# A change to a kernel

A Trainium2 kernel in raw Bass. Each change is traced through the code before it is run; then its result is given, and at the end why.

## The inputs

From the reference program:

~~~python
D_MODEL = 1024
BATCH = 1
SEQ = 512
DEPTH = 1
DEC_BATCH = 1
DEC_SEQ = 32
PAST_LEN = 128
CHUNK = 64
QBLOCK = 128
EPS = 1e-6
NEG_INF = -1e30
A_HEADS = 8
A_HEAD_DIM = 64
A_WIDTH = A_HEADS * A_HEAD_DIM
DECAY_LORA = 64
AAA_LORA = 64
GATE_LORA = 160
A_COLS = 3 * A_WIDTH + DECAY_LORA + AAA_LORA + GATE_LORA
GN_EPS = 64e-5
SPLIT_A = (A_WIDTH, 2 * A_WIDTH, 3 * A_WIDTH, 3 * A_WIDTH + DECAY_LORA,
           3 * A_WIDTH + DECAY_LORA + AAA_LORA)
B_HEADS = 4
B_HEAD_DIM = 64
B_VDIM = 2 * B_HEAD_DIM
B_QK_WIDTH = B_HEADS * 2 * B_HEAD_DIM
B_V_WIDTH = B_HEADS * B_VDIM
B_COLS = 2 * B_QK_WIDTH + B_V_WIDTH
GATE_COLS = 2 * D_MODEL
N_IN = A_COLS + B_COLS + GATE_COLS
SPLIT_IN = (A_COLS, A_COLS + B_QK_WIDTH, A_COLS + 2 * B_QK_WIDTH, A_COLS + B_COLS)
D_FF = ((8 * D_MODEL + 3 * 256 - 1) // (3 * 256)) * 256
kernel_name = 'rwkv7_diffattn_gated_streaming_encoder'
~~~

The reference program's inputs, by name, type and shape:

~~~text
x_prompt: float32 [1, 512, 1024]
x_sample: float32 [1, 32, 1024]
cache_k: float32 [1, 1, 128, 4, 2, 64]
cache_v: float32 [1, 1, 128, 4, 128]
state_wkv: float32 [1, 1, 8, 64, 64]
state_shift: float32 [1, 1, 1, 1824]
norm_mix_pre: float32 [1, 1024]
norm_mix_post: float32 [1, 1024]
norm_ffn_pre: float32 [1, 1024]
norm_ffn_post: float32 [1, 1024]
w_in: float32 [1, 1024, 5408]
b_gate: float32 [1, 2048]
rwkv_mu: float32 [1, 1824]
rwkv_w0: float32 [1, 512]
rwkv_w2: float32 [1, 64, 512]
rwkv_a0: float32 [1, 512]
rwkv_a2: float32 [1, 64, 512]
rwkv_g2: float32 [1, 160, 512]
rwkv_k_k: float32 [1, 512]
rwkv_k_a: float32 [1, 512]
rwkv_r_k: float32 [1, 8, 64]
rwkv_ln_w: float32 [1, 512]
rwkv_ln_b: float32 [1, 512]
diff_lq1: float32 [1, 64]
diff_lk1: float32 [1, 64]
diff_lq2: float32 [1, 64]
diff_lk2: float32 [1, 64]
diff_subln: float32 [1, 128]
w_out_a: float32 [1, 512, 1024]
w_out_b: float32 [1, 512, 1024]
w_o: float32 [1, 1024, 1024]
w_ffn_in: float32 [1, 1024, 5632]
w_ffn_out: float32 [1, 2816, 1024]
~~~

## The kernel

This version passes the check below. Parts that the changes do not touch are left out, as marked.

~~~python
import math
from contextlib import ExitStack
import numpy as np
import concourse.bass as bass
from concourse import mybir
ALU = mybir.AluOpType
ACT = mybir.ActivationFunctionType
AX = mybir.AxisListType
F32 = mybir.dt.float32
F32R = mybir.dt.float32r
P = 128
D = 1024
KT = D // P
SEQ, DEC, PAST = 512, 32, 128
TOK = SEQ + DEC
HALF = TOK // 2
J = TOK + 1
JS = SEQ + 1
CHUNK = 64
NCH = SEQ // CHUNK
EPS = 1e-6
NEG = -1e30
AH, AD = 8, 64
AW = AH * AD
CT = AW // P
GATE_LORA = 160
A_COLS = 3 * AW + 64 + 64 + GATE_LORA
GN_EPS = 64e-5
BH, BD_, BV = 4, 64, 128
BW = BH * BV
N_IN = A_COLS + 3 * BW + 2 * D
D_FF = ((8 * D + 3 * 256 - 1) // (3 * 256)) * 256
FT = D_FF // P
LAM_INIT = 0.8 - 0.6 * math.exp(0.0)
SCALE = BD_ ** -0.5
DECAY = math.exp(-0.5)
LEVELS = [2, 4, 8, 16, 32]
TILES = [(t * P, P) for t in range(SEQ // P)] + [(SEQ, DEC)]
NT = len(TILES)
SAMPLE = NT - 1
NC = 15
CCOL = [min(P * i, A_COLS - P) for i in range(NC)]
CR, CK, CV, CWA, CG, CG2 = 0, 4, 8, 12, 13, 14
G2P = P - 32
PV_SHIFT, PV_MU, PV_W0, PV_A0, PV_KK, PV_KA, PV_RK, PV_LNW, PV_LNB, PV_BG = 0, 15, 30, 34, 38, 42, 46, 50, 54, 58
PV_N = PV_BG + 2 * KT
K_ID, K_SC = 0, P
K_M0 = K_SC + 2 * P
K_LV = K_M0 + P
K_BD = K_LV + len(LEVELS) * 64
K_I64 = K_BD + P
K_SCAN = K_I64 + 64
K_N = K_SCAN + J
# ... lines 54 to 71 left out
DENSE = [("qkv", i) for i in range(12)] + [("c", i) for i in range(NC)]
# ... lines 73 to 76 left out
BLOCK = {d: n for n, d in enumerate(DENSE)}
DOWN_PARTS = [(0, 8), (8, 7), (15, 7)]
UNITS, SEGS = [], []
# ... lines 80 to 91 left out
UNIT_END = {u: max(n for n, s in enumerate(SEGS) if s[0] == u) + 1 for u in range(len(UNITS))}
BLOCK_END = {d: max(n for n, s in enumerate(SEGS) if s[1:] == d) + 1 for d in DENSE}
UNIT_OF = {}
# ... lines 95 to 99 left out
WKV = [(t, g) for t in range(NT) for g in range(2)]
def levels(t):
    return range(len(LEVELS) if t < SAMPLE else len(LEVELS) - 1)
def schedule():
    def dense(kind, i, part=0, parts=1):
        return ("dense", kind, i, part, parts)
    def skew(n, *stages):
        return [(st, i - k) for i in range(n + len(stages) - 1) for k, st in reversed(list(enumerate(stages)))
                if 0 <= i - k < n]
# ... lines 109 to 112 left out
    heads = [(t, h) for t in range(NT) for h in range(BH)]
    s += [("attS", *heads[0]), ("attS", *heads[1])]
    left = 0
    for i, th in enumerate(heads):
        s += pieces[:1] + [("attP", *th)] + pieces[1:2]
        if i + 2 < len(heads):
            s += [("attS", *heads[i + 2])]
        s += pieces[2:3] + [("attO", *th)]
        pieces = pieces[3:]
# ... lines 122 to 129 left out
    for c in range(CT):
        s += [("knorm", c)] + gates[:1]
        gates = gates[1:]
    s += [("krsqrt",)]
    for c in range(CT):
        s += gates[:1] + [("rw1", c)] + gates[1:2] + [("rw2", c)]
        gates = gates[2:]
    s += [("init0",)] + gates
    fill = [dense("outB", i, p, 2) for i in range(8) for p in range(2)]
    for t in range(NT):
        s += [("init",)] if t == SAMPLE else []
        for st in ("tok", "scores", "x0", "gv"):
            s += [("w", st, t, g) for g in range(2)]
        for lv in levels(t):
            for st in ("wm", "wd", "wt"):
                s += [(st, lv, t, g) for g in range(2)]
            s += fill[:1] if lv % 5 else []
            fill = fill[1:] if lv % 5 else fill
        for st in ("wu", "ef", "chain0", "q", "y") + (("chain1",) if t < SAMPLE else ()):
            s += [("w", st, t, g) for g in range(2)]
        if t >= SAMPLE - 1:
            s += [("final", t, g) for g in range(2)]
    assert len(fill) <= 0, len(fill)
    s += [("ymean", c) for c in range(CT)] + [("yvar", c) for c in range(CT)] + [("yfin", c) for c in range(CT)]
    s += [dense("outA", i) for i in range(8)]
    for r, kind in enumerate(("wo", "down")):
        for i in range(8):
            s += [dense(kind, i)] + ([("ztok", r, i - 1)] if i else [])
        s += [("ztok", r, 7)]
        s += skew(NT, "zA0", "zB", "zC") + [("ffn",)] if r == 0 else [("zA1", t) for t in range(NT)]
    return s
SCHEDULE = schedule()
def fills(step):
# ... lines 163 to 179 left out
    if k == "knorm":
        return ["q0", "q1"]
    if k == "rw1":
        return ["w0", "w1", "a0", "a1"]
    if k == "rw2":
        return ["b0", "b1"]
    if k == "init":
        return ["s"]
    if k == "w":
        return {"tok": ["t0", "t1"], "scores": ["b0", "b1", "k0", "k1"], "gv": ["gv"], "x0": ["x"], "wu": ["wu"],
                "ef": ["e0", "e1"] if step[2] < SAMPLE else ["e0"], "chain0": ["c"], "chain1": ["c"],
                "q": ["q"], "y": ["y"]}[step[1]]
    if k in ("wm", "wd", "wt"):
        return [k[1]]
    if k == "final":
        return ["f"]
    if k in ("ymean", "yvar"):
        return ["m0", "m1"]
    if k == "yfin":
        return ["g0", "g1"]
    if k == "ztok":
        return ["z0", "z1"]
    return []
FILL = {}
for _s in SCHEDULE:
    for _f in fills(_s):
        FILL[(_s, _f)] = len(FILL)
def encoder_kernel(nc, i_, o_):
    ctx = ExitStack()
    phase2 = ExitStack()
    region = ExitStack()
    def sb(name, shape, dt=F32, at=ctx):
        return at.enter_context(nc.sbuf_tensor(name, shape, dt))
    def sem(name):
        return ctx.enter_context(nc.semaphore(name))
# ... lines 215 to 233 left out
    C = sb("C", [P, NC, J + 1], at=phase2)
# ... lines 235 to 239 left out
    lt = sb("lt", [P, 2, 4, 2 * P], at=phase2)
    gt = sb("gt", [P, 2, 4, 2 * P], at=phase2)
    X = sb("X", [P, 2, 4, P], at=phase2)
    XT = sb("XT", [P, 2, 4, P], at=phase2)
    ag = sb("ag", [P, 2, 4, 2, 64], at=phase2)
    wu = sb("wu", [P, 2, 4, 2, 64], at=phase2)
# ... lines 246 to 271 left out
    AR = sb("AR", [P, CT, 2, J], at=region)
# ... lines 273 to 277 left out
    tok = sb("tok", [P, 2, 3, 4, 64], at=inner)
    ebd = sb("ebd", [P, 2, 2, 2, P], at=inner)
# ... lines 280 to 293 left out
    S = sb("S", [P, FT, 2, TOK], F32R)
# ... lines 295 to 302 left out
    dps = [ctx.enter_context(nc.psum_tensor(f"dense{i}", [P, 2, 512], F32)) for i in range(2)]
    side = [ctx.enter_context(nc.psum_tensor(f"side{i}", [P, 512], F32)) for i in range(4)]
# ... lines 305 to 309 left out
    filled = sem("filled")
# ... lines 311 to 319 left out
    s_ = {n: sem(n) for n in names.split()}
    x_sems = [sem(f"x_loaded{t}") for t in range(NT)]
    def bank(step, f):
        return side[FILL[(step, f)] % 4]
    def open_bank(pe, step, f):
        n = FILL[(step, f)]
        if n >= 4:
            pe.wait_ge(drained[n % 4], n // 4)
        return side[n % 4]
    def full_bank(eng, step, f):
        n = FILL[(step, f)]
        eng.wait_ge(filled, n + 1)
        return side[n % 4]
    def drain_sem(step, f):
        return drained[FILL[(step, f)] % 4]
    def landed(eng, step, f):
        n = FILL[(step, f)]
        eng.wait_ge(drained[n % 4], n // 4 + 1)
    def block_full(eng, d):
        eng.wait_ge(seg_done, BLOCK_END[d])
        return dps[BLOCK[d] % 2]
    def block_sem(d):
        return dense_read[BLOCK[d] % 2]
    def block_landed(eng, d):
        eng.wait_ge(dense_read[BLOCK[d] % 2], BLOCK[d] // 2 + 1)
    class Chain:
        def __init__(self, eng, s):
            self.eng, self.s, self.count = eng, s, {}
        def __call__(self, ins):
            self.mark(ins, self.s, "")
        def mark(self, ins, s, name):
            self.count[name] = self.count.get(name, 0) + 1
            ins.then_inc(s, 1)
            self.eng.wait_ge(s, self.count[name])
    def x_rows(t):
        return i_["x_prompt"][0, t * P:(t + 1) * P, :] if t < SAMPLE else i_["x_sample"][0, :, :]
    def y_rows(t):
        return o_["y_prompt"][0, t * P:(t + 1) * P, :] if t < SAMPLE else o_["y_sample"][0, :, :]
# ... lines 358 to 364 left out
    block = ctx.enter_context(nc.Block())
    def st_count(t, ch, g):
        return 4 * t + 2 * ch + g + 1
    def key_tiles(t):
        return [(kt * P, P) for kt in range(t + 1)] if t < SAMPLE else [(0, PAST), (PAST, DEC)]
    def chunks(t):
        return [(c, CHUNK) for c in range(2)] if t < SAMPLE else [(0, DEC)]
    def first(t):
        return TILES[t][0] if t < SAMPLE else JS
    N_SMALL, N_ATT = 16, 7
    @block.sync
    def _(sp):
# ... lines 377 to 380 left out
        for u, (kind, n, part) in enumerate(UNITS):
# ... lines 382 to 394 left out
            if kind in ("qkv", "gA", "gB", "c"):
                c0 = CCOL[n] if kind == "c" else COL0[kind] + n * P
                sp.dma_start(dst.rearrange("p (k n) -> p k n", k=KT), w_in[:, :, c0:c0 + P]).then_inc(raw_loaded[slot], 16)
            elif kind in ("outA", "outB"):
                w = w_oa if kind == "outA" else w_ob
                sp.dma_start(dst.rearrange("p (k n) -> p k n", k=CT), w[:, :, n * 256:(n + 1) * 256]).then_inc(
                    raw_loaded[slot], 16)
            elif kind == "wo":
                sp.dma_start(dst.rearrange("p (k n) -> p k n", k=KT), w_o[:, :, n * P:(n + 1) * P]).then_inc(
                    raw_loaded[slot], 16)
            else:
                k0, kn = DOWN_PARTS[part]
                sp.dma_start(dst[:, 0:kn * P].rearrange("p (k n) -> p k n", k=kn),
                             w_fo[:, k0:k0 + kn, n * P:(n + 1) * P]).then_inc(raw_loaded[slot], 16)
    @block.gpsimd
    def _(pool):
        def split(slot):
            nc.gpsimd.tensor_scalar(w_hi[:, slot, :], w_raw[:, slot, :], 1.0, 0.0, ALU.mult, ALU.add).then_inc(hi_split, 1)
        def split_lo(slot):
            nc.gpsimd.tensor_tensor(w_lo[:, slot, :], w_raw[:, slot, :], w_hi[:, slot, :].bitcast(F32),
                                    ALU.subtract).then_inc(w_split, 1)
        def unit(u):
            pool.wait_ge(raw_loaded[u % 2], 16 * (u // 2 + 1))
            if u >= 2:
                pool.wait_ge(seg_done, UNIT_END[u - 2])
            split(u % 2)
            pool.wait_ge(hi_split, u + 1)
            split_lo(u % 2)
# ... lines 423 to 435 left out
    def ffn_mm(pe, three, b, u):
        for n in range(KT):
            ins = three(dps[b % 2], w_hi[:, u % 2, n * P:(n + 1) * P], w_lo[:, u % 2, n * P:(n + 1) * P],
                        h2_hi[:, n, :], h2_lo[:, n, :], n == 0, n == KT - 1)
        ins.then_inc(seg_done, 1)
    def wkv_pe(pe, step, transposes, close):
        t, g = step[2], step[3]
        n, j0 = TILES[t][1], first(t)
        heads = [(c, p) for c in range(2) for p in range(2)]
        if step[0] in ("wm", "wd", "wt"):
            lv = step[1]
            s = LEVELS[lv]
        if step[0] == "wm":
# ... lines 449 to 452 left out
            for h in range(4):
                rhs = X[0:n, g, h, 0:n].rearrange("p (b u s) -> p b u s", u=2, s=s)[:, :, 0, :]
                out = b[0:n, h * 64:h * 64 + n // 2].rearrange("p (b s) -> p b s", s=s)
                ins = pe.matmul(out, lt[0:n, g, h, 0:n], rhs, start=True, stop=True)
            close(ins, step, "m")
            return
        if step[0] == "wd":
            b = open_bank(pe, step, "d")
            landed(pe, ("wm", lv, t, g), "m")
            if lv:
                landed(pe, ("wt", lv - 1, t, g), "t")
            for h in range(4):
                ins = pe.matmul(b[0:n, h * 64:h * 64 + n // 2], XT[0:n, g, h, 0:n], mc[0:n, g, h, 0:n // 2],
                                start=True, stop=True)
            close(ins, step, "d")
            return
        if step[0] == "wt":
            landed(pe, ("wd", lv, t, g), "d")
            transposes(step, "t", [(h * n, X[0:n, g, h, 0:n]) for h in range(4)])
            return
        st = step[1]
        if st == "tok":
            if (t, g) == (0, 0):
                pe.wait_ge(s_["rw_done"], CT)
            transposes(step, "t0", [((2 * q + c) * P, C[:, blk + 2 * g + c, 1 + j0:1 + j0 + n])
                                    for q, blk in enumerate((CR, CK)) for c in range(2)])
            transposes(step, "t1", [(c * P, C[:, CV + 2 * g + c, 1 + j0:1 + j0 + n]) for c in range(2)]
                       + [((2 + c) * P, AR[:, 2 * g + c, 0, j0:j0 + n]) for c in range(2)])
        elif st == "scores":
            for f, blk in (("b", CR), ("k", CK)):
                for p in range(2):
                    b = open_bank(pe, step, f"{f}{p}")
                    lo, hi = 64 * p, 64 * p + 64
                    for c in range(2):
                        ins = pe.matmul(b[0:n, c * 2 * n:(c + 1) * 2 * n].rearrange("p (u i) -> p u i", u=2),
                                        C[lo:hi, blk + 2 * g + c, 1 + j0:1 + j0 + n], AR[lo:hi, 2 * g + c, :, j0:j0 + n],
                                        start=True, stop=True)
                    close(ins, step, f"{f}{p}")
        elif st == "gv":
            b = open_bank(pe, step, "gv")
            landed(pe, ("w", "tok", t, g), "t1")
            landed(pe, ("w", "scores", t, g), "k0")
            landed(pe, ("w", "scores", t, g), "k1")
            for h in range(4):
                ins = pe.matmul(b[0:n, h * 64:(h + 1) * 64], gt[0:n, g, h, 0:n], tok[0:n, g, 2, h, :], start=True, stop=True)
            close(ins, step, "gv")
        elif st == "x0":
            pe.wait_ge(s_["xt_init"], 2 * t + g + 1)
            transposes(step, "x", [(h * n, XT[0:n, g, h, 0:n]) for h in range(4)])
        elif st == "wu":
            b = open_bank(pe, step, "wu")
            landed(pe, ("wt", levels(t)[-1], t, g), "t")
            landed(pe, ("w", "gv", t, g), "gv")
            for h in range(4):
                ins = pe.matmul(b[0:n, h * P:(h + 1) * P], XT[0:n, g, h, 0:n],
                                ag[0:n, g, h, :, :].rearrange("p u v -> p (u v)"), start=True, stop=True)
            close(ins, step, "wu")
        elif st == "ef":
            landed(pe, ("w", "wu", t, g), "wu")
            landed(pe, ("w", "tok", t, g), "t0")
            for ch, ln in chunks(t):
                b = open_bank(pe, step, f"e{ch}")
                r0, r1 = 64 * ch, 64 * ch + ln
                for c, p in heads:
                    h = 2 * c + p
                    out = b[64 * p:64 * p + 64, c * P:(c + 1) * P]
                    pe.matmul(out[:, 0:64], wu[r0:r1, g, h, 0, :], tok[r0:r1, g, 0, h, :], start=True, stop=True)
                    pe.matmul(out[:, 64:P], tok[r0:r1, g, 0, h, :], wu[r0:r1, g, h, 1, :], start=True, stop=False)
                    ins = pe.matmul(out[:, 64:P], tok[r0:r1, g, 1, h, :], tok[r0:r1, g, 2, h, :], start=False, stop=True)
                close(ins, step, f"e{ch}")
        elif st in ("chain0", "chain1"):
            ch = int(st[-1])
            b = open_bank(pe, step, "c")
            landed(pe, ("w", "ef", t, g), f"e{ch}")
            if t == SAMPLE:
                landed(pe, ("init",), "s")
            elif (t, ch) == (0, 0):
                pe.wait_ge(s_["zeroed"], 1)
            else:
                pe.wait_ge(s_["st_bd"], st_count(t - 1 + ch, 1 - ch, g))
            for c in range(2):
                ins = pe.matmul(b[:, c * 64:(c + 1) * 64], ebd[:, g, ch, c, :], mcur[:, g, c, :], start=True, stop=True)
            close(ins, step, "c")
        elif st == "q":
            b = open_bank(pe, step, "q")
            for p in range(2):
                landed(pe, ("w", "scores", t, g), f"b{p}")
            for c, p in heads:
                h = 2 * c + p
                ins = pe.matmul(b[64 * p:64 * p + 64, c * n:(c + 1) * n], wu[0:n, g, h, 0, :], lt[0:n, g, h, P:P + n],
                                start=True, stop=True)
            close(ins, step, "q")
        elif st == "y":
            b = open_bank(pe, step, "y")
            landed(pe, ("w", "q", t, g), "q")
            for c in range(2):
                for p in range(2):
                    h = 2 * c + p
                    out = b[64 * p:64 * p + 64, c * n:(c + 1) * n]
                    pe.matmul(out, wu[0:n, g, h, 1, :], lt[0:n, g, h, P:P + n], start=True, stop=False)
                    pe.matmul(out, tok[0:n, g, 2, h, :], gt[0:n, g, h, P:P + n], start=False, stop=True)
                for ch, ln in chunks(t):
                    if ch:
                        pe.wait_ge(s_["st_bd"], st_count(t, 0, g))
                    ins = pe.matmul(b[:, c * n + 64 * ch:c * n + 64 * ch + ln], mbd[:, g, ch, c, :],
                                    qT[:, g, c, 64 * ch:64 * ch + ln], start=False, stop=True, skip_group_check=True)
            close(ins, step, "y")
    @block.tensor
    def _(pe):
        count = [0]
        def close(ins, step, f):
            assert FILL[(step, f)] == count[0], (step, f)
            count[0] += 1
            ins.then_inc(filled, 1)
        def three(acc, whi, wlo, rhi, rlo, first, final):
            for n, (w, r) in enumerate(((whi, rhi), (whi, rlo), (wlo, rhi))):
                for hf in range(2):
                    ins = pe.matmul(acc[:, hf, 0:HALF], w, r[:, hf * HALF:(hf + 1) * HALF],
                                    start=first and n == 0, stop=final and n == 2)
            return ins
        def dense(kind, i, part, nparts):
            d = (kind, i)
            b = BLOCK[d]
            if kind in ("qkv", "c") and b == 0:
                landed(pe, ("normB", SAMPLE), "n1")
            if kind == "outB":
                landed(pe, ("ofin", SAMPLE), "o")
            if kind == "outA":
                pe.wait_ge(s_["y_done"], 2 * CT)
            if kind == "wo":
                pe.wait_ge(s_["mix_done"], 8)
            if kind == "down":
                pe.wait_ge(s_["f_lo"], FT)
            if b >= 2 and part == 0:
                pe.wait_ge(dense_read[b % 2], b // 2)
            acc = dps[b % 2]
            parts = UNIT_OF[d]
            for p, (u, seg) in enumerate(parts):
                pe.wait_ge(w_split, u + 1)
                if kind in ("outA", "outB"):
                    hi, lo = (y_hi, y_lo) if kind == "outA" else (o_hi, o_lo)
                    ops = [(k * 256 + (i % 2) * P, hi[:, k, :], lo[:, k, :]) for k in range(CT)]
                elif kind == "wo":
                    ops = [(k * P, S[:, k, 0, :], S[:, k, 1, :]) for k in range(KT)]
                elif kind == "down":
                    k0, kn = DOWN_PARTS[p]
                    ops = [(k * P, S[:, k0 + k, 0, :], S[:, k0 + k, 1, :]) for k in range(kn)]
                else:
                    ops = [(k * P, h_hi[:, k, :], h_lo[:, k, :]) for k in range(KT)]
                here = range(len(ops) * part // nparts, len(ops) * (part + 1) // nparts)
                for n in here:
                    c, rh, rl = ops[n]
                    ins = three(acc, w_hi[:, u % 2, c:c + P], w_lo[:, u % 2, c:c + P], rh, rl,
                                p == 0 and n == 0, p == len(parts) - 1 and n == len(ops) - 1)
                if part == nparts - 1:
                    ins.then_inc(seg_done, 1)
        def transposes(step, f, pieces):
            b = open_bank(pe, step, f)
            for c0, src in pieces:
                n, m = src.shape[0], src.shape[1]
                ins = pe.transpose(b[0:m, c0:c0 + n], src, ident[0:n, 0:n])
            close(ins, step, f)
        pe.wait_ge(s_["ident_loaded"], 16)
        for step in SCHEDULE:
# ... lines 617 to 693 left out
            elif k == "rw1":
# ... lines 695 to 697 left out
                for f, lo in (("w", 0), ("a", 64)):
                    for i, (a, b_) in enumerate(((0, HALF), (HALF, J))):
                        b = open_bank(pe, step, f"{f}{i}")
                        close(pe.matmul(b[:, 0:b_ - a], wa2[lo:lo + 64, c * P:(c + 1) * P],
                                        C[lo:lo + 64, CWA, 1 + a:1 + b_], start=True, stop=True), step, f"{f}{i}")
            elif k == "rw2":
                c = step[1]
                pe.wait_ge(s_["rw_bo"], c + 1)
                for i, (a, b_) in enumerate(((0, HALF), (HALF, J))):
                    b = open_bank(pe, step, f"b{i}")
                    close(pe.matmul(b[:, 0:b_ - a], cst[:, K_BD:K_BD + P], tmp[:, 5, a:b_], start=True, stop=True),
                          step, f"b{i}")
            elif k == "init":
                pe.wait_ge(s_["init_loaded"], 32)
                transposes(step, "s", [(c * P, sio[:, c, :]) for c in range(CT)])
            elif k in ("w", "wm", "wd", "wt"):
                wkv_pe(pe, step, transposes, close)
            elif k == "final":
                _, t, g = step
                pe.wait_ge(s_["st_bd"], st_count(t, len(chunks(t)) - 1, g))
                transposes(step, "f", [(c * P, mbd[:, g, len(chunks(t)) % 2, c, :]) for c in range(2)])
            elif k in ("ymean", "yvar"):
                c = step[1]
                if k == "ymean":
                    landed(pe, ("w", "y", SAMPLE, c // 2), "y")
                    src = AR[:, c, 1, :]
                else:
                    pe.wait_ge(s_["y_sq"], c + 1)
                    src = AR[:, c, 0, :]
                for i, (a, b_) in enumerate(((0, HALF), (HALF, J))):
                    b = open_bank(pe, step, f"m{i}")
                    close(pe.matmul(b[:, 0:b_ - a], cst[:, K_BD:K_BD + P], src[:, a:b_], start=True, stop=True),
                          step, f"m{i}")
            elif k == "yfin":
                c = step[1]
                for i, (a, b_) in enumerate(((0, HALF), (HALF, J))):
                    b = open_bank(pe, step, f"g{i}")
                    pe.matmul(b[:, 0:b_ - a], g2a[:, c * P:(c + 1) * P], C[:, CG, 1 + a:1 + b_], start=True, stop=False)
                    close(pe.matmul(b[:, 0:b_ - a], g2b[G2P:P, c * P:(c + 1) * P], C[G2P:P, CG2, 1 + a:1 + b_],
                                    start=False, stop=True), step, f"g{i}")
            elif k == "ztok":
                _, r, i = step
# ... lines 740 to 763 left out
    def _(act):
        A = Chain(act, ach)
        n_stored = [0]
        f_act = nc.scalar.activation
        def store(dst, src):
            act.dma_start(dst, src).then_inc(stored, 16)
            n_stored[0] += 1
        def drain(ins, step, f):
            ins.then_inc(drain_sem(step, f), 1)
        def halves(hi, step, f, t0, n, name, k0):
            b = full_bank(act, step, f)
            f_act(hi[:, k0:k0 + 4, t0:t0 + n], b[:, 0:4 * n].rearrange("p (k n) -> p k n", k=4), ACT.Copy).then_inc(
                s_[name], 1)
        def rows(ap2, r0, n):
            act.dma_start(pv_rows[r0:r0 + n, :], ap2).then_inc(s_["small_loaded"], 16)
# ... lines 779 to 797 left out
        for step in SCHEDULE:
# ... lines 799 to 923 left out
            elif k == "w":
                _, st, t, g = step
                n, j0 = TILES[t][1], first(t)
                if st == "tok":
                    b = full_bank(act, step, "t0")
                    drain(f_act(tok[0:n, g, 0:2, :, :].rearrange("p q h v -> p (q h v)"), b[0:n, 0:512], ACT.Copy), step, "t0")
                    b = full_bank(act, step, "t1")
                    A(f_act(tok[0:n, g, 2, :, :].rearrange("p h v -> p (h v)"), b[0:n, 0:256], ACT.Copy))
                    drain(f_act(ag[0:n, g, :, 0, :], b[0:n, 256:512].rearrange("p (h v) -> p h v", h=4), ACT.Copy), step, "t1")
                elif st == "gv":
                    b = full_bank(act, step, "gv")
                    drain(f_act(ag[0:n, g, :, 1, :], b[0:n, 0:256].rearrange("p (h v) -> p h v", h=4), ACT.Copy), step, "gv")
                elif st == "x0":
                    b = full_bank(act, step, "x")
                    drain(f_act(X[0:n, g, :, 0:n], b[0:n, 0:4 * n].rearrange("p (h i) -> p h i", h=4), ACT.Copy), step, "x")
                elif st == "wu":
                    b = full_bank(act, step, "wu")
                    drain(f_act(wu[0:n, g, :, :, :].rearrange("p h u v -> p (h u v)"), b[0:n, 0:512], ACT.Copy, scale=-1.0),
                          step, "wu")
                elif st == "y":
                    b = full_bank(act, step, "y")
                    drain(f_act(AR[:, 2 * g:2 * g + 2, 1, j0:j0 + n], b[:, 0:2 * n].rearrange("p (c i) -> p c i", c=2),
                                ACT.Copy), step, "y")
            elif k == "wt":
                t, g = step[2], step[3]
                n = TILES[t][1]
                b = full_bank(act, step, "t")
                drain(f_act(XT[0:n, g, :, 0:n], b[0:n, 0:4 * n].rearrange("p (h i) -> p h i", h=4), ACT.Copy), step, "t")
            elif k == "final":
                _, t, g = step
                b = full_bank(act, step, "f")
                act.wait_ge(stored, 16 * n_stored[0])
                bv = b[:, 0:2 * P].rearrange("p (c k) -> p c k", c=2)
                A(f_act(sout[0:64, :, :], bv[0:64, :, 0:64], ACT.Copy))
                drain(f_act(sout[64:P, :, :], bv[64:P, :, 64:P], ACT.Copy), step, "f")
                landed(act, step, "f")
                store(o_["wkv_prompt" if t < SAMPLE else "wkv_sample"][0, 0, 4 * g:4 * g + 4].rearrange(
                    "(c p) v k -> (p v) c k", p=2), sout[:, :, :])
            elif k == "yvar":
                c = step[1]
                for i, (a, b_) in enumerate(((0, HALF), (HALF, J))):
                    b = full_bank(act, step, f"m{i}")
                    drain(f_act(AR[:, c, 0, a:b_], b[:, 0:b_ - a], ACT.Sqrt, scale=1.0 / AD, bias=GN_EPS), step, f"m{i}")
            elif k == "yfin":
                c = step[1]
# ... lines 969 to 997 left out
            elif k == "ffn":
                pa, pb_ = dps[FFN_BLOCK0 % 2], dps[(FFN_BLOCK0 + 1) % 2]
                def pair(j, before):
                    act.wait_ge(seg_done, j * 2 + (FFN_SEG0 + 1))
                    if before:
                        act.wait_ge(dense_read[FFN_BLOCK0 % 2], j + FFN_BLOCK0 // 2)
                    f_act(f_t.rearrange("p (a b) -> p a b", a=2), pa[:, :, 0:HALF], ACT.Tanh, scale=0.5).then_inc(
                        s_["f_tanh"], 1)
                    act.wait_ge(dense_read[(FFN_BLOCK0 + 1) % 2], j + ((FFN_BLOCK0 + 1) // 2 + 1))
                    dst = S[:, bass.ds(j, 1), 0, :] if before else S[:, 0:1, 0, :]
                    f_act(dst, f_s.unsqueeze(1), ACT.Copy, scale=0.5).then_inc(s_["f_hi"], 1)
                pair(0, False)
                with act.Fori(1, FT) as j:
                    pair(j, True)
            elif k == "dense":
# ... lines 1013 to 1029 left out
                elif kind in ("gA", "gB"):
                    col = PV_BG + i + (KT if kind == "gB" else 0)
                    dst = (mb if kind == "gB" else ga)[:, i, :].rearrange("p (a b) -> p a b", a=2)
                    f_act(dst, acc[:, :, 0:HALF], ACT.Tanh, scale=0.5, bias=pvh[:, col:col + 1]).then_inc(block_sem(d), 1)
                elif kind in ("wo", "down"):
                    if d == ("wo", 0):
# ... lines 1036 to 1045 left out
        act.wait_ge(stored, 16 * n_stored[0])
        act.wait_ge(kout_stored[0], 16 * 3)
        act.wait_ge(kout_stored[1], 16 * 2)
    @block.vector
    def _(dve):
        V = Chain(dve, vch)
        vec = nc.vector
        def drain(ins, step, f):
            ins.then_inc(drain_sem(step, f), 1)
            landed(dve, step, f)
        def low(hi, lo, step, f, t0, n, name, count, k0):
            b = full_bank(dve, step, f)
            dve.wait_ge(s_[name], count)
            drain(vec.tensor_tensor(lo[:, k0:k0 + 4, t0:t0 + n], b[:, 0:4 * n].rearrange("p (k n) -> p k n", k=4),
                                    hi[:, k0:k0 + 4, t0:t0 + n].bitcast(F32), ALU.subtract), step, f)
        for step in SCHEDULE:
            k = step[0]
            if k == "params":
                landed(dve, step, "pv")
# ... lines 1065 to 1179 left out
            elif k == "rw2":
                c = step[1]
                V(vec.tensor_tensor(t1, t4, t1, ALU.mult))
                dve.wait_ge(s_["rw_e2"], c + 1)
                V(vec.tensor_tensor(AR[:, c, 0, :], t4, t0, ALU.mult))
                V(vec.tensor_tensor(C[:, CR + c, 1:1 + J], t1, t2, ALU.mult))
                for i, (a, b_) in enumerate(((0, HALF), (HALF, J))):
                    b = full_bank(dve, step, f"b{i}")
# ... lines 1188 to 1190 left out
            elif k == "init0":
                V(vec.memset(sio[:, :, :], 0.0))
                V(vec.memset(ebd[:, :, :, :], 0.0))
                V(vec.memset(mcur[:, :, :, :], 0.0))
                V.mark(vec.memset(mbd[:, :, :, :, :], 0.0), s_["zeroed"], "zeroed")
            elif k == "init":
                b = full_bank(dve, step, "s")
                bv = b[:, 0:512].rearrange("p (g c k) -> p g c k", g=2, c=2)
                for g in range(2):
                    V(vec.tensor_copy(mbd[:, g, 0, :, :], bv[:, g, :, :]))
                V(vec.tensor_copy(mcur[0:64, :, :, :], bv[0:64, :, :, 0:64]))
                drain(vec.tensor_copy(mcur[64:P, :, :, :], bv[64:P, :, :, 64:P]), step, "s")
            elif k == "w":
                _, st, t, g = step
                n, j0 = TILES[t][1], first(t)
                if st == "scores":
                    mask = cst[0:n, K_SC:K_SC + 2 * P].rearrange("p (u i) -> p u i", u=2)[:, :, 0:n]
                    mask = mask.unsqueeze(1).broadcast_to([n, 2, 2, n])
                    for f, dst in (("b", lt), ("k", gt)):
                        for p in range(2):
                            b = full_bank(dve, step, f"{f}{p}")
                            o = dst[0:n, g, p::2, :].rearrange("p c (u i) -> p c u i", u=2)[:, :, :, 0:n]
                            drain(vec.tensor_tensor(o, b[0:n, 0:4 * n].rearrange("p (c u i) -> p c u i", c=2, u=2), mask,
                                                    ALU.mult), step, f"{f}{p}")
                elif st == "x0":
                    m0 = cst[0:n, K_M0:K_M0 + n].unsqueeze(1).broadcast_to([n, 4, n])
                    idb = ident[0:n, 0:n].unsqueeze(1).broadcast_to([n, 4, n])
                    xt = XT[0:n, g, :, 0:n]
                    V(vec.tensor_tensor(xt, lt[0:n, g, :, 0:n], m0, ALU.mult))
                    V.mark(vec.tensor_tensor(xt, idb, xt, ALU.subtract), s_["xt_init"], "xt_init")
                elif st == "ef":
                    for ch, ln in chunks(t):
                        b = full_bank(dve, step, f"e{ch}")
                        bv = b[:, 0:2 * P].rearrange("p (c u k) -> p c u k", c=2, u=2)
                        for p in range(2):
                            lo, hi = 64 * p, 64 * p + 64
                            i64 = cst[lo:hi, K_I64:K_I64 + 64].unsqueeze(1).broadcast_to([64, 2, 64])
                            V(vec.tensor_tensor(ebd[lo:hi, g, ch, :, lo:hi], bv[lo:hi, :, 0, :], i64, ALU.add))
                        drain(vec.tensor_copy(ff[:, g, ch, :, :], bv[:, :, 1, :]), step, f"e{ch}")
                elif st in ("chain0", "chain1"):
                    ch = int(st[-1])
                    b = full_bank(dve, step, "c")
                    q = 2 * t + ch if t < SAMPLE else NCH
                    drain(vec.tensor_tensor(mt[:, g, :, :], b[:, 0:P].rearrange("p (c v) -> p c v", c=2), ff[:, g, ch, :, :],
                                            ALU.add), step, "c")
                    pe_ = pend[:, 2 * g:2 * g + 2, q:q + 1]
                    for p in range(2):
                        lo, hi = 64 * p, 64 * p + 64
                        vec.tensor_tensor(mbd[lo:hi, g, 1 - ch, :, lo:hi], mt[lo:hi, g, :, :],
                                          pe_[lo:hi].broadcast_to([64, 2, 64]), ALU.mult)
                    V.mark(vec.tensor_tensor(mcur[:, g, :, :], mt[:, g, :, :], pe_.broadcast_to([P, 2, 64]), ALU.mult),
                           s_["st_bd"], "st_bd")
                elif st == "q":
                    b = full_bank(dve, step, "q")
                    drain(vec.tensor_tensor(qT[:, g, :, 0:n], b[:, 0:2 * n].rearrange("p (c i) -> p c i", c=2),
                                            AR[:, 2 * g:2 * g + 2, 1, j0:j0 + n], ALU.add), step, "q")
            elif k == "wm":
                _, lv, t, g = step
                n = TILES[t][1]
                b = full_bank(dve, step, "m")
                mask = cst[0:n, K_LV + 64 * lv:K_LV + 64 * lv + n // 2].unsqueeze(1).broadcast_to([n, 4, n // 2])
                drain(vec.tensor_tensor(mc[0:n, g, :, 0:n // 2], b[0:n, 0:256].rearrange("p (h i) -> p h i", h=4)[:, :, 0:n // 2],
                                        mask, ALU.mult), step, "m")
            elif k == "wd":
                _, lv, t, g = step
                n = TILES[t][1]
                s = LEVELS[lv]
                b = full_bank(dve, step, "d")
                xv = X[0:n, g, :, 0:n].rearrange("p h (b u s) -> p h b u s", u=2, s=s)[:, :, :, 0, :]
                bv = b[0:n, 0:256].rearrange("p (h i) -> p h i", h=4)[:, :, 0:n // 2].rearrange("p h (b s) -> p h b s", s=s)
                drain(vec.tensor_tensor(xv, xv, bv, ALU.subtract), step, "d")
            elif k == "ymean":
                c = step[1]
                for i, (a, b_) in enumerate(((0, HALF), (HALF, J))):
                    b = full_bank(dve, step, f"m{i}")
                    drain(vec.scalar_tensor_tensor(out=AR[:, c, 1, a:b_], in0=b[:, 0:b_ - a], scalar=-1.0 / AD,
                                                   in1=AR[:, c, 1, a:b_], op0=ALU.mult, op1=ALU.add), step, f"m{i}")
                V.mark(vec.tensor_tensor(AR[:, c, 0, :], AR[:, c, 1, :], AR[:, c, 1, :], ALU.mult), s_["y_sq"], "y_sq")
            elif k == "yfin":
                c = step[1]
                y = AR[:, c, 1, :]
                landed(dve, ("yvar", c), "m0")
                landed(dve, ("yvar", c), "m1")
                V(vec.reciprocal(AR[:, c, 0, :], AR[:, c, 0, :]))
                V(vec.tensor_tensor(y, y, AR[:, c, 0, :], ALU.mult))
                V(vec.tensor_scalar(y, y, pv[:, PV_LNW + c:PV_LNW + c + 1], pv[:, PV_LNB + c:PV_LNB + c + 1], ALU.mult, ALU.add))
                V(vec.tensor_tensor(y, y, bonus[:, c, :], ALU.add))
                for i, (a, b_) in enumerate(((0, HALF), (HALF, J))):
                    b = full_bank(dve, step, f"g{i}")
                    drain(vec.tensor_tensor(AR[:, c, 1, a:b_], b[:, 0:b_ - a], AR[:, c, 1, a:b_], ALU.mult), step, f"g{i}")
                for i, (a, b_, u) in enumerate(((0, SEQ, 0), (SEQ, TOK, JS))):
                    dve.wait_ge(s_["y_hi_done"], 2 * c + i + 1)
                    V.mark(vec.tensor_tensor(y_lo[:, c, a:b_], AR[:, c, 1, u:u + b_ - a], y_hi[:, c, a:b_].bitcast(F32),
                                             ALU.subtract), s_["y_done"], "y_done")
            elif k == "ztok":
                _, r, i = step
                b = full_bank(dve, step, "z0")
                drain(vec.tensor_copy(z[:, 0:4, i * P:(i + 1) * P], b[:, 0:512].rearrange("p (t n) -> p t n", t=4)), step, "z0")
                b = full_bank(dve, step, "z1")
                drain(vec.tensor_copy(z[0:DEC, SAMPLE, i * P:(i + 1) * P], b[0:DEC, 0:P]), step, "z1")
            elif k in ("zA0", "zA1"):
# ... lines 1292 to 1298 left out
                V(vec.scalar_tensor_tensor(out=z[0:n, t, :], in0=z[0:n, t, :], scalar=rstd[0:n, t:t + 1],
                                           in1=gain[0:n, :], op0=ALU.mult, op1=ALU.mult))
                dst = x1 if r == 0 else z
                V.mark(vec.tensor_tensor(dst[0:n, t, :], x1[0:n, t, :], z[0:n, t, :], ALU.add), s_["zres"], "zres")
            elif k == "zB":
                t = step[1]
# ... lines 1305 to 1315 left out
            elif k == "ffn":
# ... lines 1317 to 1320 left out
                def pair(j, loop):
# ... lines 1322 to 1328 left out
                    vec.tensor_tensor(fs2, fs2, dps[sb_][:, :, 0:HALF], ALU.mult).then_inc(dense_read[sb_], 1)
                    dve.wait_ge(dense_read[sb_], j + (b0 + 1))
                    dve.wait_ge(s_["f_hi"], j + 1)
                    hi = S[:, bass.ds(j, 1), 0, :] if loop else S[:, 0:1, 0, :]
# ... lines 1333 to 1338 left out
            elif k == "dense":
# ... lines 1340 to 1349 left out
                elif kind == "outA":
                    block_landed(dve, ("gA", i))
                    acc = block_full(dve, d)
                    vec.scalar_tensor_tensor(out=mixt[:, :].rearrange("p (a b) -> p a b", a=2),
                                             in0=ga[:, i, :].rearrange("p (a b) -> p a b", a=2), scalar=1.0,
                                             in1=acc[:, :, 0:HALF], op0=ALU.add, op1=ALU.mult).then_inc(block_sem(d), 1)
                    block_landed(dve, d)
                    block_landed(dve, ("outB", i))
# ... lines 1358 to 1363 left out
_INS = ["x_prompt", "x_sample", "cache_k", "cache_v", "state_wkv", "state_shift", "norm_mix_pre", "norm_mix_post",
# ... lines 1365 to 1367 left out
_OUTS = [("y_prompt", (1, SEQ, D)), ("y_sample", (1, DEC, D)), ("k_prompt", (1, 1, SEQ, BH, 2, BD_)),
# ... lines 1369 to 1371 left out
def kernel(**inputs):
# ... lines 1373 to 1375 left out
    arrays, ins, outs = {}, {}, {}
    for name in _INS:
        a = np.ascontiguousarray(inputs[name])
        arrays[f"in_{name}"] = a
        ins[name] = nc.dram_tensor(f"in_{name}", a.shape, F32, kind="ExternalInput").ap()
    arrays["in_cst"] = constants()
    ins["cst"] = nc.dram_tensor("in_cst", (P, K_N), F32, kind="ExternalInput").ap()
    for name, shape in _OUTS:
        outs[name] = nc.dram_tensor(f"out_{name}", shape, F32, kind="ExternalOutput").ap()
# ... lines 1385 to 1388 left out
~~~

## The check

Each version is built for the chip and then run in the instruction-level simulator with its race detector on. The run must end, and the outputs must be finite and agree with the reference within bounds. A version can fail by a data race, a semaphore race, a deadlock, NaN or inf, wrong values, a read of memory that it has not written, or a refusal by the build. The simulator fills memory that was never written with NaN and refuses most reads of bytes that still belong to an earlier tile.

## Change 1, to the kernel above

~~~diff
--- before.py
+++ after.py
@@ -136,20 +136,28 @@
         gates = gates[2:]
     s += [("init0",)] + gates
     fill = [dense("outB", i, p, 2) for i in range(8) for p in range(2)]
+    def filler(n):
+        out, fill[:n] = fill[:n], []
+        return out
     for t in range(NT):
         s += [("init",)] if t == SAMPLE else []
-        for st in ("tok", "scores", "x0", "gv"):
+        for st in ("tok", "sb", "sk"):
+            s += [("w", st, t, g) for g in range(2)]
+        s += filler(1)
+        for st in ("x0", "gv"):
             s += [("w", st, t, g) for g in range(2)]
         for lv in levels(t):
             for st in ("wm", "wd", "wt"):
                 s += [(st, lv, t, g) for g in range(2)]
-            s += fill[:1] if lv % 5 else []
-            fill = fill[1:] if lv % 5 else fill
-        for st in ("wu", "ef", "chain0", "q", "y") + (("chain1",) if t < SAMPLE else ()):
+        s += filler(1)
+        for st in ("wu", "ef", "chain0", "q", "ya"):
+            s += [("w", st, t, g) for g in range(2)]
+        s += filler(2 if t == 0 else 1)
+        for st in ("yb",) + (("chain1",) if t < SAMPLE else ()):
             s += [("w", st, t, g) for g in range(2)]
         if t >= SAMPLE - 1:
             s += [("final", t, g) for g in range(2)]
-    assert len(fill) <= 0, len(fill)
+    assert not fill
     s += [("ymean", c) for c in range(CT)] + [("yvar", c) for c in range(CT)] + [("yfin", c) for c in range(CT)]
     s += [dense("outA", i) for i in range(8)]
     for r, kind in enumerate(("wo", "down")):
@@ -186,9 +194,9 @@
     if k == "init":
         return ["s"]
     if k == "w":
-        return {"tok": ["t0", "t1"], "scores": ["b0", "b1", "k0", "k1"], "gv": ["gv"], "x0": ["x"], "wu": ["wu"],
+        return {"tok": ["t0", "t1"], "sb": ["b0", "b1"], "sk": ["k0", "k1"], "ya": [], "gv": ["gv"], "x0": ["x"], "wu": ["wu"],
                 "ef": ["e0", "e1"] if step[2] < SAMPLE else ["e0"], "chain0": ["c"], "chain1": ["c"],
-                "q": ["q"], "y": ["y"]}[step[1]]
+                "q": ["q"], "yb": ["y"]}[step[1]]
     if k in ("wm", "wd", "wt"):
         return [k[1]]
     if k == "final":
@@ -478,21 +486,21 @@
                                     for q, blk in enumerate((CR, CK)) for c in range(2)])
             transposes(step, "t1", [(c * P, C[:, CV + 2 * g + c, 1 + j0:1 + j0 + n]) for c in range(2)]
                        + [((2 + c) * P, AR[:, 2 * g + c, 0, j0:j0 + n]) for c in range(2)])
-        elif st == "scores":
-            for f, blk in (("b", CR), ("k", CK)):
-                for p in range(2):
-                    b = open_bank(pe, step, f"{f}{p}")
-                    lo, hi = 64 * p, 64 * p + 64
-                    for c in range(2):
-                        ins = pe.matmul(b[0:n, c * 2 * n:(c + 1) * 2 * n].rearrange("p (u i) -> p u i", u=2),
-                                        C[lo:hi, blk + 2 * g + c, 1 + j0:1 + j0 + n], AR[lo:hi, 2 * g + c, :, j0:j0 + n],
-                                        start=True, stop=True)
-                    close(ins, step, f"{f}{p}")
+        elif st in ("sb", "sk"):
+            f, blk = ("b", CR) if st == "sb" else ("k", CK)
+            for p in range(2):
+                b = open_bank(pe, step, f"{f}{p}")
+                lo, hi = 64 * p, 64 * p + 64
+                for c in range(2):
+                    ins = pe.matmul(b[0:n, c * 2 * n:(c + 1) * 2 * n].rearrange("p (u i) -> p u i", u=2),
+                                    C[lo:hi, blk + 2 * g + c, 1 + j0:1 + j0 + n], AR[lo:hi, 2 * g + c, :, j0:j0 + n],
+                                    start=True, stop=True)
+                close(ins, step, f"{f}{p}")
         elif st == "gv":
             b = open_bank(pe, step, "gv")
             landed(pe, ("w", "tok", t, g), "t1")
-            landed(pe, ("w", "scores", t, g), "k0")
-            landed(pe, ("w", "scores", t, g), "k1")
+            landed(pe, ("w", "sk", t, g), "k0")
+            landed(pe, ("w", "sk", t, g), "k1")
             for h in range(4):
                 ins = pe.matmul(b[0:n, h * 64:(h + 1) * 64], gt[0:n, g, h, 0:n], tok[0:n, g, 2, h, :], start=True, stop=True)
             close(ins, step, "gv")
@@ -536,24 +544,26 @@
         elif st == "q":
             b = open_bank(pe, step, "q")
             for p in range(2):
-                landed(pe, ("w", "scores", t, g), f"b{p}")
+                landed(pe, ("w", "sb", t, g), f"b{p}")
             for c, p in heads:
                 h = 2 * c + p
                 ins = pe.matmul(b[64 * p:64 * p + 64, c * n:(c + 1) * n], wu[0:n, g, h, 0, :], lt[0:n, g, h, P:P + n],
                                 start=True, stop=True)
             close(ins, step, "q")
-        elif st == "y":
-            b = open_bank(pe, step, "y")
+        elif st == "ya":
+            b = open_bank(pe, ("w", "yb", t, g), "y")
+            for c, p in heads:
+                h = 2 * c + p
+                out = b[64 * p:64 * p + 64, c * n:(c + 1) * n]
+                pe.matmul(out, wu[0:n, g, h, 1, :], lt[0:n, g, h, P:P + n], start=True, stop=False)
+                pe.matmul(out, tok[0:n, g, 2, h, :], gt[0:n, g, h, P:P + n], start=False, stop=True)
+        elif st == "yb":
+            b = bank(step, "y")
             landed(pe, ("w", "q", t, g), "q")
-            for c in range(2):
-                for p in range(2):
-                    h = 2 * c + p
-                    out = b[64 * p:64 * p + 64, c * n:(c + 1) * n]
-                    pe.matmul(out, wu[0:n, g, h, 1, :], lt[0:n, g, h, P:P + n], start=True, stop=False)
-                    pe.matmul(out, tok[0:n, g, 2, h, :], gt[0:n, g, h, P:P + n], start=False, stop=True)
-                for ch, ln in chunks(t):
-                    if ch:
-                        pe.wait_ge(s_["st_bd"], st_count(t, 0, g))
+            for ch, ln in chunks(t):
+                if ch:
+                    pe.wait_ge(s_["st_bd"], st_count(t, 0, g))
+                for c in range(2):
                     ins = pe.matmul(b[:, c * n + 64 * ch:c * n + 64 * ch + ln], mbd[:, g, ch, c, :],
                                     qT[:, g, c, 64 * ch:64 * ch + ln], start=False, stop=True, skip_group_check=True)
             close(ins, step, "y")
@@ -719,7 +729,7 @@
             elif k in ("ymean", "yvar"):
                 c = step[1]
                 if k == "ymean":
-                    landed(pe, ("w", "y", SAMPLE, c // 2), "y")
+                    landed(pe, ("w", "yb", SAMPLE, c // 2), "y")
                     src = AR[:, c, 1, :]
                 else:
                     pe.wait_ge(s_["y_sq"], c + 1)
@@ -940,7 +950,7 @@
                     b = full_bank(act, step, "wu")
                     drain(f_act(wu[0:n, g, :, :, :].rearrange("p h u v -> p (h u v)"), b[0:n, 0:512], ACT.Copy, scale=-1.0),
                           step, "wu")
-                elif st == "y":
+                elif st == "yb":
                     b = full_bank(act, step, "y")
                     drain(f_act(AR[:, 2 * g:2 * g + 2, 1, j0:j0 + n], b[:, 0:2 * n].rearrange("p (c i) -> p c i", c=2),
                                 ACT.Copy), step, "y")
@@ -1052,7 +1062,6 @@
         vec = nc.vector
         def drain(ins, step, f):
             ins.then_inc(drain_sem(step, f), 1)
-            landed(dve, step, f)
         def low(hi, lo, step, f, t0, n, name, count, k0):
             b = full_bank(dve, step, f)
             dve.wait_ge(s_[name], count)
@@ -1203,16 +1212,18 @@
             elif k == "w":
                 _, st, t, g = step
                 n, j0 = TILES[t][1], first(t)
-                if st == "scores":
+                if st in ("sb", "sk"):
                     mask = cst[0:n, K_SC:K_SC + 2 * P].rearrange("p (u i) -> p u i", u=2)[:, :, 0:n]
                     mask = mask.unsqueeze(1).broadcast_to([n, 2, 2, n])
-                    for f, dst in (("b", lt), ("k", gt)):
-                        for p in range(2):
-                            b = full_bank(dve, step, f"{f}{p}")
-                            o = dst[0:n, g, p::2, :].rearrange("p c (u i) -> p c u i", u=2)[:, :, :, 0:n]
-                            drain(vec.tensor_tensor(o, b[0:n, 0:4 * n].rearrange("p (c u i) -> p c u i", c=2, u=2), mask,
-                                                    ALU.mult), step, f"{f}{p}")
-                elif st == "x0":
+                    f, dst = ("b", lt) if st == "sb" else ("k", gt)
+                    for p in range(2):
+                        b = full_bank(dve, step, f"{f}{p}")
+                        o = dst[0:n, g, p::2, :].rearrange("p c (u i) -> p c u i", u=2)[:, :, :, 0:n]
+                        drain(vec.tensor_tensor(o, b[0:n, 0:4 * n].rearrange("p (c u i) -> p c u i", c=2, u=2), mask,
+                                                ALU.mult), step, f"{f}{p}")
+                    if st == "sk":
+                        continue
+                    landed(dve, step, "b1")
                     m0 = cst[0:n, K_M0:K_M0 + n].unsqueeze(1).broadcast_to([n, 4, n])
                     idb = ident[0:n, 0:n].unsqueeze(1).broadcast_to([n, 4, n])
                     xt = XT[0:n, g, :, 0:n]
@@ -1225,7 +1236,7 @@
                         for p in range(2):
                             lo, hi = 64 * p, 64 * p + 64
                             i64 = cst[lo:hi, K_I64:K_I64 + 64].unsqueeze(1).broadcast_to([64, 2, 64])
-                            V(vec.tensor_tensor(ebd[lo:hi, g, ch, :, lo:hi], bv[lo:hi, :, 0, :], i64, ALU.add))
+                            vec.tensor_tensor(ebd[lo:hi, g, ch, :, lo:hi], bv[lo:hi, :, 0, :], i64, ALU.add)
                         drain(vec.tensor_copy(ff[:, g, ch, :, :], bv[:, :, 1, :]), step, f"e{ch}")
                 elif st in ("chain0", "chain1"):
                     ch = int(st[-1])
@@ -1233,6 +1244,7 @@
                     q = 2 * t + ch if t < SAMPLE else NCH
                     drain(vec.tensor_tensor(mt[:, g, :, :], b[:, 0:P].rearrange("p (c v) -> p c v", c=2), ff[:, g, ch, :, :],
                                             ALU.add), step, "c")
+                    landed(dve, step, "c")
                     pe_ = pend[:, 2 * g:2 * g + 2, q:q + 1]
                     for p in range(2):
                         lo, hi = 64 * p, 64 * p + 64
~~~

### Trace

1. Hunks in order.
 - Schedule: `filler(n)`. "scores" splits into "sb"/"sk", and "y" into "ya"/"yb". The outB halves move.
 - `fills`: the same names are rekeyed, and "ya" fills nothing.
 - PE scores: the f loop becomes a step. gv and q wait under the new keys.
 - PE y: "ya" opens the y bank and runs the wu/tok products for all four heads. "yb" adds the state products into the same bank, and its ch loop is now outside its c loop.
 - ymean (PE) and y (ACT): rekeyed.
 - DVE `drain`: loses `landed(dve, step, f)`.
 - DVE sb/sk: the XT start moves into "sb" behind `landed(dve, step, "b1")`.
 - DVE ef: the ebd adds lose `V(...)`.
 - DVE chain: gains `landed(dve, step, "c")`.

2. Filler count. `s += filler(1)` after the level loop is at the tile's indentation, so it runs once per tile. Tile 0 takes 1+1+2 = 4 and tiles 1 to 4 take 3 each, so 4+12 = 16 = 8 blocks × 2 parts. `assert not fill` holds. `out, fill[:n] = fill[:n], []` builds the right side first, so the halves are returned and then removed in order.

3. Fill numbering. `close` asserts `FILL[(step, f)] == count[0]`. After "q" come ya(g0), ya(g1), an outB dense and yb(g0), yb(g1). "ya" closes nothing, and outB works in `dps`. If q of g1 is fill m, the y banks are m+1 and m+2, and these are the next two closes. `open_bank(pe, ("w","yb",t,g), "y")` waits for the drain of fills m-3 and m-2. Those are earlier fills whose drains do not depend on ya or yb, so no cycle appears.

4. XT started in "sb". Could it overwrite XT still in use? The last PE reader of the previous tile is "wu", which precedes this tile's sb matmuls in PE order, and matmuls complete in program order. DVE has waited `filled` for b0 and b1. The ACT writer "wt" was landed by PE before "wu". The xt_init marks still come in the order (t, g), so `2 * t + g + 1` fits. `landed(dve, step, "b1")` comes before the read of lt. The b0 write precedes b1 on the strict FIFO VectorE queue, with its own earlier increment. The `continue` for "sk" sits in the step loop, so "sk" does not restart XT.

5. Operands of "ya". wu was landed by "ef", lt by "q" (b0, b1), and gt by "gv" (k0, k1). The tok third part is written by ACT and held by its chain before t1 drains, which "gv" waits for. All of these are earlier on PE. The next tile's overwrites of lt and gt wait for fills that follow "ya" on PE, so they are ordered.

6. Bits in the y bank. Can both c groups stay open between "ya" and "yb"? For t = 0, n = 128, `heads` runs (0,0), (0,1), (1,0), (1,1). Head (0,0) writes partitions 0-63, columns 0-127, with start=True and then start=False. Head (1,0) writes partitions 0-63, columns 128-255, with start=True in the same bank. By the Trainium skill's PSUM page, a `first_mm` matmul clears the written bits of the whole 2 KiB bank over the quadrants that it writes. It therefore clears the bits of columns 0-127 set by head (0,0). Head (1,1) does the same on partitions 64-127.

7. Following that into "yb": with ch = 0, c = 0, the matmul into `b[:, 0:64]` has start=False and finds clear bits, so it overwrites. With ch = 1, columns 64-127 are overwritten too. The c = 0 output loses the wu/lt and tok/gt terms. The old loop finished c = 0, state product included, before c = 1 opened. `skip_group_check=True` does not restore bits. The values of half the heads are finite and wrong, on every schedule, and would be seen when outputs are compared.

8. The removed wait in `drain`: which DVE instructions read what a drain on DVE just wrote?
 - chain: reads mt after the added `landed(dve, step, "c")`. Closed.
 - ff: read after `full_bank(c)`. PE closed c after `landed` on `e{ch}`, so the write is complete.
 - X in "wd": the next level's fill d follows wt of this level, which waited for this d. Closed through PE.
 - mc, qT, lt and gt: consumed by PE behind `landed`.
 - init's mcur and mbd: PE waits "s" before the chain.
 - ebd: disjoint halves, then a drain on the same in-order queue which PE waits for.

9. ymean is not edited on DVE. For c = 0 the loop drains m0 into `AR[:, c, 1, 0:HALF]` and m1 into `AR[:, c, 1, HALF:J]`. The next DVE instruction is `vec.tensor_tensor(AR[:, c, 0, :], AR[:, c, 1, :], AR[:, c, 1, :], ALU.mult)`. Is there any wait between m1's write and this read? `full_bank` for m1 stands before the m1 write and waits for PE only. After it there is none: `drain` now only increments `drained`, and `V.mark` waits after its own instruction. m0 has no completion wait either.

10. Does issue order close it? The Trainium skill's VectorE page says that the per-op DRAIN does not make a same-engine read after write safe, and that without a semaphore the tail of a tile just written was read stale. Here the reader covers the tail of the m1 write immediately. The old `landed` was the only order. This is an unordered pair for all four c, whatever the timing.

11. Remaining drains. yfin's g0 and g1 writes are followed by a wait on `y_hi_done`, whose ACT side is left out. The ztok to zA read, the attention drains, rw2's tail and the knorm lines are also partly left out. They are not needed for the finding, and any unguarded one would be of the same kind.

12. Weighing. Two faults are certain. The cleared bits in "ya" give wrong values, noticed only by the comparison after the run. The ymean read after write on DVE lost its only wait and would be reported by the race detector while the program runs, before any comparison. The forecast is a data race on AR, with wrong values behind it.

Verdict before the run: it fails with a data race (chance of passing: 3 in 100).

### Result

The version failed with a data race.

~~~text
RaceCondition: Single-core race (core 0)
READ(AR) without proper synchronization with prior op WRITE(AR) which is DVE instruction #679, but this READ is only synchronized with DVE instructions through #677.
Prior Instruction I-10403 : DVE TensorScalarPtr wait:S[filled]>=436 out=[dt.float32@AR_set+545:[[4360, 128], [1, 272]]] in=[dt.float32@side3_set:[[512, 128], [1, 272]], -0.015625, dt.float32@AR_set+545:[[4360, 128], [1, 272]]] op0=AluOpType.mult reverse0=False op1=AluOpType.add reverse1=False apply_transpose=False is_tensor_scalar_addr=False is_scalar_tensor_tensor=True is_tensor_tensor_scan=False negate_second_output=False  update:S[drained3]++1
Current Instruction I-10406 : DVE TensorTensor out=[dt.float32@AR_set:[[4360, 128], [1, 545]]] in=[dt.float32@AR_set+545:[[4360, 128], [1, 545]], dt.float32@AR_set+545:[[4360, 128], [1, 545]]] op=AluOpType.mult  update:S[y_sq]++1
~~~

## Trying a fix

Steps 9 and 10 found this. Instruction #679 is ymean's m0 write for c = 0: plane offset 545, 272 columns, side3. The square, I-10406, reads it and m1. The repair waits for both. ztok's last writes likely need the same; steps 6 and 7 name the cleared bits, mended too.

~~~diff
--- before.py
+++ after.py
@@ -556,6 +556,8 @@
                 h = 2 * c + p
                 out = b[64 * p:64 * p + 64, c * n:(c + 1) * n]
-                pe.matmul(out, wu[0:n, g, h, 1, :], lt[0:n, g, h, P:P + n], start=True, stop=False)
-                pe.matmul(out, tok[0:n, g, 2, h, :], gt[0:n, g, h, P:P + n], start=False, stop=True)
+                pe.matmul(out, wu[0:n, g, h, 1, :], lt[0:n, g, h, P:P + n], start=c == 0, stop=False,
+                          skip_group_check=c == 1)
+                pe.matmul(out, tok[0:n, g, 2, h, :], gt[0:n, g, h, P:P + n], start=False, stop=True,
+                          skip_group_check=c == 1)
         elif st == "yb":
             b = bank(step, "y")
@@ -1278,4 +1280,6 @@
                     drain(vec.scalar_tensor_tensor(out=AR[:, c, 1, a:b_], in0=b[:, 0:b_ - a], scalar=-1.0 / AD,
                                                    in1=AR[:, c, 1, a:b_], op0=ALU.mult, op1=ALU.add), step, f"m{i}")
+                landed(dve, step, "m0")
+                landed(dve, step, "m1")
                 V.mark(vec.tensor_tensor(AR[:, c, 0, :], AR[:, c, 1, :], AR[:, c, 1, :], ALU.mult), s_["y_sq"], "y_sq")
             elif k == "yfin":
@@ -1301,4 +1305,7 @@
                 b = full_bank(dve, step, "z1")
                 drain(vec.tensor_copy(z[0:DEC, SAMPLE, i * P:(i + 1) * P], b[0:DEC, 0:P]), step, "z1")
+                if i == 7:
+                    landed(dve, step, "z0")
+                    landed(dve, step, "z1")
             elif k in ("zA0", "zA1"):
                 r, t = int(k[-1]), step[1]
~~~

Both writes finish before the square reads AR, and the z writes before zA. Each c = 0 head clears its own quadrants once; the c = 1 columns then have clear bits, so their first product overwrites and nothing clears c = 0 again. They start no group, hence the marker that the state products already carry. Matmul order and fill counts stay. The left-out DVE lines after ymean, chiefly zB, remain the main risk. Chance of passing: 84 in 100.

The patched version passed the check.

The patched version passed, though it was not run on a chip. The pass confirms that the waits before the square close the race on AR. The `start=c == 0` hunk agrees with the bank-wide clear, and the comparison passed with it, but no run tested it alone. The patch keeps the split and the fillers. The `ztok` waits were a guess at the left-out `zA` lines. No run shows that they are needed, so they may be order to spare.

## Why change 1 failed

The rule behind the message: a read needs a wait that proves the write before it complete, on the same engine too, where an explicit drain between them serves as well. The Trainium skill's VectorE page agrees that the per-op DRAIN does not make such a read safe. Before the change the `landed` inside the vector `drain` gave that wait after each half.

Chip harm from the race is unclear. The page's stale case read a tail at once and vanished with one intervening op. Here m1 stands between m0 and the reader, and the reader reaches m1's tail last.

The trace in hindsight. Steps 9 and 10 decided it. Step 9 led with m1, while the message names m0, which that step also listed as unguarded.

Step 10 overstates the chip's danger in "the reader covers the tail of the m1 write immediately": the reader is the next instruction, but it starts at column 0 of 545 and reaches m1's columns, 272 to 544, last.

The counts in steps 2 and 3 hold when recomputed: 16 halves, and fills m-3 and m-2.

The failing run does not show the second fault of steps 6 and 7, since it ended with the race and no output was compared. It follows from the PSUM page's bank-wide clear. The patched version does not have it, because `start=c == 0` clears once per partition half. Step 11 rested on left-out lines; the patched version passed with no new wait in `yfin`.

To carry over. When a helper such as `drain` on VectorE or ScalarE loses its own completion wait, list every same-engine reader of what it wrote, and every same-engine overwrite of what it wrote or read, and find before each an explicit drain or a semaphore wait on that completion, or on that of a later compute instruction of the same in-order queue, as `landed(dve, step, "b1")` also covers the b0 write; a wait on another engine's next fill does not serve unless that fill was itself ordered after that completion.
